# A change to a kernel

A Trainium2 kernel in raw Bass. Each change is traced through the code before it is run; then its result is given, and at the end why.

## The inputs

From the reference program:

~~~python
D_MODEL = 1024
BATCH = 1
SEQ = 512
DEPTH = 1
HEAD_DIM = 64
ATTN_SCALE = HEAD_DIM ** -0.5
SWA_Q_HEADS = 8
SWA_KV_HEADS = 2
SWA_GROUP = SWA_Q_HEADS // SWA_KV_HEADS
SWA_WINDOW = 128
SWA_BLOCK = 128
MOBA_HEADS = 8
MOBA_BLOCK = 256
MOBA_TOPK = 3
MOBA_Q_CHUNK = 32
NUM_BUCKETS = 32
MAX_EXACT = NUM_BUCKETS // 2
MAX_DISTANCE = 2048
N_ATTN_HEADS = SWA_Q_HEADS + MOBA_HEADS
SWA_Q_W = SWA_Q_HEADS * HEAD_DIM
SWA_KV_W = SWA_KV_HEADS * HEAD_DIM
MOBA_W = MOBA_HEADS * HEAD_DIM
N_BRANCHES = 2
IN_WIDTHS = (SWA_Q_W, SWA_KV_W, SWA_KV_W, MOBA_W, MOBA_W, MOBA_W, D_MODEL, D_MODEL)
IN_TOTAL = SWA_Q_W + 2 * SWA_KV_W + 3 * MOBA_W + N_BRANCHES * D_MODEL
D_FF = 4 * D_MODEL
N_MOD = 6
RMS_EPS = 1e-6
DEPTH_2 = 2
CHUNK = 64
N_A = DEPTH_2 // 2
N_B = DEPTH_2 - N_A
CONV_WIDTH = 3
N_HEADS = 16
HEAD_DIM_2 = D_MODEL // N_HEADS
D_FF_2 = -(-8 * D_MODEL // (3 * 256)) * 256
Q_BLOCK = 128
LN_EPS = 1e-5
DEEPNORM_ALPHA = (2.0 * DEPTH_2) ** 0.25
def setup_inputs(seed=0):
    out = dict(first_inputs(seed))
    for name, value in second_inputs(seed + 1).items():
        if name != "x":
            out[name + "_2"] = value
    return out
def setup_inputs(seed=0):
    import zlib
    import numpy as np
    out = dict(_drawn_inputs(seed))
    spreads = {}
    factors = {'norm1_g': 8.0,
     'norm2_g': 3.367,
     'attn_sinks': 64.0,
     'final_g': 2.922,
     'b_ada_2': 4.093,
     'w_ada_kv_2': 2.913,
     'b_ada_kv_2': 8.0,
     'w_k_2': 5.517,
     'w_f_2': 8.0,
     'b_f_2': 8.0,
     'attn_w_q_2': 5.52}
    for name, (base, spread) in spreads.items():
        noise = np.random.default_rng([zlib.crc32(name.encode()), seed]).standard_normal(out[name].shape)
        drawn = base * np.exp(spread * noise) if base else spread * noise
        out[name] = __import__('jax').numpy.asarray(drawn.astype(out[name].dtype))
    for name, factor in factors.items():
        out[name] = (out[name] * factor).astype(out[name].dtype)
    return out
~~~

## The kernel

This version passes the check below. Parts that the changes do not touch are left out, as marked.

~~~python
import math
from contextlib import ExitStack
import numpy as np
import concourse.bass as bass
from concourse import mybir
F = mybir.dt.float32
R = mybir.dt.float32r
ALU = mybir.AluOpType
ACT = mybir.ActivationFunctionType
P = 128
T = 512
D = 1024
KT = D // P
# ... lines 14 to 19 left out
NW = 2
NRAW = 2
# ... lines 22 to 33 left out
SKEW = P * 648
# ... lines 35 to 55 left out
class Signal:
    def __init__(self, sem):
        self.sem, self.n, self.at = sem, 0, {}
    def up(self, *event, by=1):
        self.n += by
        return self.also(*event, by=by)
    def also(self, *event, by=1):
        assert self.at.setdefault(event, self.n) == self.n, event
        return by
# ... lines 65 to 67 left out
    def wait_ge(self, signal, *event):
        if self.counting:
            return
        value = signal.at[event]
        if value > self.met.get(signal.sem.name, 0):
            self.met[signal.sem.name] = value
            self.eng.wait_ge(signal.sem, value)
# ... lines 75 to 81 left out
SLOTS = []
# ... lines 83 to 86 left out
ROLE = {}
# ... lines 88 to 90 left out
def plan_ffn2(l):
    gate, up, down = (f"{w}{l}" for w in ("gate", "up", "down"))
# ... lines 93 to 99 left out
        for hf in range(2):
# ... lines 101 to 108 left out
    for hf in range(2):
# ... lines 110 to 148 left out
def mlp_bank(f, hf):
    return hf if f == 7 else (f + hf) % 2
# ... lines 151 to 171 left out
    kind, slot = job
# ... lines 173 to 271 left out
ADA_SUMS, ADA_LOADS, ADA_REST, ADA_BUF = {}, {}, {}, {}
def stream_ada():
    nxt = ADA_STREAM
    for name, first, hold, end, rate, nbuf in ADA_PARTS:
# ... lines 276 to 295 left out
def build(nc, a, out_t, scratch):
    with ExitStack() as ctx:
# ... lines 298 to 301 left out
        banks = ctx.enter_context(nc.psum_tensor("ps", [P, 8 * T], F))
        psum = [banks[:, T * i:T * (i + 1)] for i in range(8)]
        x_t = sb(ctx, [KT, T], F)
        raw = sb(ctx, [NRAW, 2048], F)
        WH = sb(ctx, [NW, 2048], R)
        WL = sb(ctx, [NW, 2048], R)
# ... lines 308 to 316 left out
        ada_mem, norm_mem = {}, {}
# ... lines 318 to 370 left out
        with ExitStack() as ph:
            Q2 = sb(ph, [16, T], R)
# ... lines 373 to 393 left out
        def ada_buffer(j):
            part, i = ADA_BUF[j]
# ... lines 396 to 404 left out
        col4 = cols[:, 56:64]
        X = [x_t[:, k, :] for k in range(KT)]
        HH = halves(H_t)
        hq = halves(KVt[:, 0:8192].rearrange("p (s k n) -> p s k n", s=2, k=KT))
# ... lines 409 to 414 stand in the diff
        bias_b = [xf[:, 2560:3072], xf[:, 3072:3584]]
        vt_b = X[7]
        AF = xf[:, 2560:3072]
        z1, z2, z3 = (xf[0:32, 512 * i:512 * (i + 1)] for i in range(3))
# ... lines 419 to 469 left out
        def mcol(v, k):
            return mods[:, v * 8 + k:v * 8 + k + 1]
        def slot_view(t, n):
            kt, w = SHAPE[SLOTS[n][0]]
            return t[:, n % NW, :].rearrange("p (kt n) -> p kt n", kt=kt)
        V0, V1 = 6, 12
        def head1(h):
            if h < 8:
                t, g = h // 2, h // 4
                kv = KV1[0]
                return dict(kind="swa", sink=small[:, h:h + 1], q=Qa[:, h, :], qt=("qa", t),
# ... lines 481 to 483 left out
                            r0=64 * (h % 2), s0=64 * g, table=h, width=256)
# ... lines 485 to 522 left out
        mm, = signals("matmul_group_done")
# ... lines 524 to 527 left out
        x_in = signals("x0_landed x1_landed xr0_landed xr1_landed")
# ... lines 529 to 538 left out
        a_evac, a_hi, a_norm, a_exp, a_gate = signals("act_evacuated act_hi_half act_norm_step act_probabilities act_forget")
        d_cols, d_ada, d_lo, d_evac, x_res, d_norm, d_soft, d_fox = signals(
            "dve_columns dve_ada_sum dve_lo_half dve_evacuated residual_added dve_norm_step dve_softmax_step dve_forget")
        p_lo, p_sum, p_ew, p_x, p_zero, p_fox = signals(
# ... lines 543 to 546 left out
        def ada_landed(j):
            part, i = ADA_BUF[j]
# ... lines 549 to 562 left out
        def program_pe(pe, on):
            slot, freed = [0], {}
# ... lines 565 to 569 left out
            def claim(b):
                for signal, event in freed.pop(b, ()):
                    on.wait_ge(signal, *event)
            def mm3(o, wh, wl, xh, xl, first, last):
                pe.matmul(o, wh, xh, start=first, stop=False)
                pe.matmul(o, wh, xl, start=False, stop=False)
                return pe.matmul(o, wl, xh, start=False, stop=last)
            def of_h(site):
                return lambda k: (HH[0][:, k, :], HH[1][:, k, :], [(lows_of(site), (site, k))])
            def highs_first(s, n, src, bset, name):
                hi, lo = slot_view(WH, n), slot_view(WL, n)
                for kt in range(4):
                    xh, xl, ready = src(kt)
                    on.wait_ge(a_hi, name, kt)
                    for i in range(4):
                        if kt == 0:
                            claim(4 * bset + i)
                        pe.matmul(psum[4 * bset + i][:, :], hi[:, kt, blocks[i]], xh, start=kt == 0, stop=False)
                    for i in range(4):
                        pe.matmul(psum[4 * bset + i][:, :], lo[:, kt, blocks[i]], xh, start=False, stop=False)
                    for signal, event in ready:
                        on.wait_ge(signal, *event)
                    for i in range(4):
                        ins = pe.matmul(psum[4 * bset + i][:, :], hi[:, kt, blocks[i]], xl, start=False, stop=False)
# ... lines 594 to 600 stand in the diff
                    if normed and not s:
                        highs_first(s, n, src, bset, normed)
# ... lines 603 to 622 stand in the diff
                            if i == 1 and mid:
                                mid()
# ... lines 625 to 630 stand in the diff
                                    freed[4 * bset + i] = frees(i)
                            if kt == 2 and first:
                                first()
                        if not final:
                            ins.then_inc(mm.sem, mm.up("slot", n))
                        else:
                            mm.also("slot", n)
            def norm_shift(site, spare, signal, *event):
                claim(spare)
                on.wait_ge(signal, *event)
                pe.matmul(psum[spare][:, :], ones, X[0], start=True, stop=True).then_inc(mm.sem, mm.up(site, "shift"))
# ... lines 642 to 646 left out
            def norm_finish(site, layer, acc, rs_last):
                m = norm_mem[site]
                q, d, r = psum[3], psum[7], psum[5]
                idle = site != "n1"
                claim(3)
                if layer:
# ... lines 653 to 665 stand in the diff
                    pe.matmul(d[:, :], ones, m["dsum"], start=True, stop=True).then_inc(mm.sem, mm.up(site, "mean"))
                    freed[7] = [(d_norm, (site, "centred", 7))]
                else:
                    on.wait_ge(acc, "acc", site, 6 if idle else 7)
                    for i, c in enumerate(blocks):
                        ins = pe.matmul(q[:, i:i + 1], m["acc"][:, c], ones[:, 0:1], start=i == 0, stop=not idle,
# ... lines 672 to 679 stand in the diff
                    if idle:
                        idle_products(1)
                freed[3] = [(a_norm, (site, "root"))]
                claim(5)
                on.wait_ge(d_norm, site, "recip")
                for i, c in enumerate(blocks):
# ... lines 686 to 749 left out
            def job_unit(name, n, i, u, bank, site):
                hi, lo = slot_view(WH, n), slot_view(WL, n)
# ... lines 752 to 763 left out
                else:
                    on.wait_ge(lows_of(site), site, u)
                    ins = mm3(psum[bank][:, :], hi[:, u, blocks[i]], lo[:, u, blocks[i]], HH[0][:, u, :], HH[1][:, u, :],
                              u == 0, u == 7)
                if u == 7:
                    ins.then_inc(mm.sem, mm.up("job", n, i))
# ... lines 770 to 785 stand in the diff
                    ins.then_inc(mm.sem, mm.up("op", k))
                    if k % 2:
                        mm.also("slot", n)
                    freed[bank] = [(x_res, ("op", k))]
# ... lines 790 to 814 left out
            on.wait_ge(d_cols, "neg")
# ... lines 816 to 847 left out
            for hf in range(2):
                if hf:
                    gemm_a("w_in", 0, 2304 + 512, 2, of_h("h1"), 0, ("ga", 1), lambda i: [(a_evac, ("ga", 1, i))])
                gemm_a("w_branch_a", 0, 512 * hf, 1, of_a, 1, ("ya", hf), lambda i, hf=hf: [(d_evac, ("ya", hf, i))])
                gemm_a("w_in", 0, 3328 + 512 * hf, 2, of_h("h1"), 0, ("gb", hf), lambda i, hf=hf: [(a_evac, ("gb", hf, i))])
                gemm_a("w_branch_b", 0, 512 * hf, 1, of_b, 1, ("yb", hf), lambda i, hf=hf: [(d_evac, ("yb", hf, i))])
# ... lines 854 to 860 stand in the diff
                if what == "in":
                    gemm_a("w_mlp_in", 0, 512 * f, 2, of_h("h2"), f % 2, ("mi", f), lambda i, f=f: [(a_evac, ("mi", f, i))],
                           normed=None if f else "h2")
                    continue
# ... lines 865 to 871 stand in the diff
            at_end("pe", 3, mm)
            for hf in range(2):
                gemm_a("conv_w_in_2", 0, 1024 + 512 * hf, 2, of_h("h3"), hf, ("gc", hf), lambda i, hf=hf: [(a_evac, ("gc", hf, i))],
                       normed=None if hf else "h3", mid=(lambda: norm_shift("n4", 3, p_x, "n3", 0)) if hf else None)
                gemm_a("conv_w_in_2", 0, 2048 + 512 * hf, 2, of_h("h3"), 1 - hf, ("cv", hf), lambda i, hf=hf: [(d_evac, ("cv", hf, i))])
                gemm_a("conv_w_in_2", 0, 512 * hf, 2, of_h("h3"), hf, ("gb2", hf), lambda i, hf=hf: [(d_evac, ("gb2", hf, i))])
# ... lines 878 to 884 stand in the diff
                l = ROLE[n][0]
                take(*SLOTS[n])
                b = bank_set(n)
                hi, lo = slot_view(WH, n), slot_view(WL, n)
# ... lines 889 to 905 left out
                on.wait_ge(d_in, "lo", l, 3)
# ... lines 907 to 921 left out
            def ffn2(l, site, h):
                def hidden(f, k):
                    return hidden_of(l, f)[:, 0, k % 4, :], hidden_of(l, f)[:, 1, k % 4, :]
                def down4():
                    n = take("C", f"down{l}", 2560, 0)
                    slot_lo(on, n)
                    hi, lo = slot_view(WH, n), slot_view(WL, n)
                    for hf in range(2):
                        for kt in range(2):
                            on.wait_ge(d_lo, "act2", l, 4, kt)
                            for i in range(4):
# ... lines 933 to 937 left out
                                if kt == 1:
                                    ins.then_inc(mm.sem, mm.up("dn", l, 4, hf, i))
# ... lines 940 to 944 left out
                while slot[0] in ROLE and ROLE[slot[0]][0] == l:
                    n = slot[0]
                    what, f, part = ROLE[n][1:]
                    if in_products(n):
                        if (what, f, part) == ("gate", 5, 0):
                            norm_shift(site, 3, x_res, "dn", l, 3, 0)
                        seven_products(n)
                    elif what == "down4":
                        down4()
# ... lines 954 to 960 stand in the diff
            mm.also("end of h4")
            norm_finish("n5", True, d_norm, "times")
            at_end("pe", 5, mm)
            def forget():
                claim(0)
# ... lines 966 to 972 left out
            for hf in range(2):
                gemm_a("attn_w_q_2", 0, 512 * hf, 2, lambda k: (hq[0][:, k, :], hq[1][:, k, :], [(d_lo, ("hq", k))]), hf,
                       ("q2", hf), lambda i, hf=hf: [(d_lo, ("q2", 4 * hf + i))], first=forget if hf else None,
                       normed=None if hf else "hq")
# ... lines 977 to 1025 left out
        def places_of_values(name, bank, pair):
            vv = v_view(kv_of[name])
            src = psum[bank][:, :].rearrange("p (t n) -> p t n", t=2)
# ... lines 1029 to 1042 left out
        def turned_free(on, st, h, g):
            if h:
                last = {"causal": g, "swa": 2 * g + 1}[heads[st][h - 1]["kind"]]
# ... lines 1046 to 1065 left out
        def program_act(act, on):
            slot = [0]
            def convert(n):
# ... lines 1069 to 1071 left out
                act.activation(WH[:, n % NW, :], raw[:, n % NRAW, :], ACT.Copy).then_inc(w_hi.sem, w_hi.up("slot", n))
            def piece(n, c):
# ... lines 1074 to 1077 left out
                act.activation(WH[:, n % NW, s], raw[:, n % NRAW, s], ACT.Copy).then_inc(w_hi.sem, w_hi.up("slot", n, c))
            def take(count):
                for _ in range(count):
                    slot[0] += 1
                    if slot[0] < len(SLOTS) and slot[0] not in PIECED:
                        convert(slot[0])
            def square(site, k, signal, *event):
# ... lines 1085 to 1090 stand in the diff
                dst = m["sq"][(k - 1) % 2] if k else m["acc"]
                act.activation(dst, X[k], ACT.Square).then_inc(a_norm.sem, a_norm.up(site, "sq", k))
            def root(site, layer, eps):
                v, q = col4[:, 0:4], psum[3]
                if layer:
                    on.wait_ge(mm, site, "means")
                    act.activation(col4[:, 4:8], psum[1][:, 0:4], ACT.Square).then_inc(a_norm.sem, a_norm.up(site, "squared"))
                    on.wait_ge(d_norm, site, "var")
                    act.activation(v, v, ACT.Sqrt, bias=eps).then_inc(a_norm.sem, a_norm.up(site, "root"))
                else:
                    on.wait_ge(mm, site, "sums")
                    act.activation(v, q[:, 0:4], ACT.Sqrt, bias=eps).then_inc(a_norm.sem, a_norm.up(site, "root"))
            def shift(site, spare):
                on.wait_ge(mm, site, "shift")
                act.activation(norm_mem[site]["s"], psum[spare][:, :], ACT.Copy, scale=8.0).then_inc(
                    a_norm.sem, a_norm.up(site, "shift"))
            def modulate(site, name, k, src, A, B, fold, dst):
# ... lines 1108 to 1110 left out
                on.wait_ge(d_cols, *fold)
                on.wait_ge(d_norm, site, "times", k)
                if name in H_FREE:
                    on.wait_ge(mm, H_FREE[name])
                act.activation(dst[0][:, k, :], src, ACT.Identity, bias=B[:, k:k + 1], scale=A[:, k:k + 1]).then_inc(
# ... lines 1116 to 1118 left out
                act.activation(b, src, ACT.Identity, bias=B[:, k:k + 1], scale=A[:, k:k + 1]).then_inc(
                    a_norm.sem, a_norm.up(site, "mod", name, k))
# ... lines 1121 to 1123 left out
            def normed(site, name, A, B, fold, src=None):
# ... lines 1125 to 1139 left out
            def evacuate(name, n, i, bank):
# ... lines 1141 to 1145 left out
                    act.activation(sg_b[k], psum[bank][:, :], ACT.Copy).then_inc(a_evac.sem, a_evac.up("gate", k))
# ... lines 1147 to 1149 left out
                else:
                    kv_free(on, name)
                    on.wait_ge(mm, "job", n, i)
                    src, hi, lo = places_of_values(name, bank, i)
# ... lines 1154 to 1162 left out
            def attention(st, tiles_done, turns_done):
                tile, turn = tiles_done, turns_done
                for step in moved(stage_steps[st], ACT_MOVES[st]):
# ... lines 1166 to 1182 left out
                    elif what == "t":
                        h, g = step[1:]
                        src, hi, lo = weights_turned(st, h, g, 2 + turn % 2)
# ... lines 1186 to 1323 left out
            def ffn2(l, site):
# ... lines 1325 to 1347 left out
                for n in sorted(n for n in ROLE if ROLE[n][0] == l):
                    what, f, part = ROLE[n][1:]
# ... lines 1350 to 1385 left out
                                a_turn.sem, a_turn.up("hi", l, i))
# ... lines 1387 to 1460 left out
        def program_dve(dve, on):
# ... lines 1462 to 1465 left out
                    w_lo_d.sem, w_lo_d.up("slot", n))
# ... lines 1467 to 1471 left out
                    ins.then_inc(w_lo_d.sem, w_lo_d.up("slot", n))
# ... lines 1473 to 1495 left out
            def silu(which, *parts):
                on.wait_ge(a_norm, "silu", which)
# ... lines 1498 to 1502 left out
            def mod_bias(col0, n, vcol):
                ada_summed(on, ada_columns(col0, n)[-1])
                on.wait_ge(vec_in, "landed")
                dve.tensor_tensor(mods[:, col0:col0 + n], mods[:, col0:col0 + n], vec[:, vcol:vcol + n], ALU.add).then_inc(
                    d_cols.sem, d_cols.up("mod", col0))
            def fold(name, A, B, v_shift, v_scale, g, b, *mod):
                on.wait_ge(d_cols, "mod", *mod)
                dve.scalar_tensor_tensor(out=A, in0=mod8(v_scale), scalar=1.0, in1=g, op0=ALU.add, op1=ALU.mult)
                if b is None:
                    dve.tensor_copy(B, mod8(v_shift)).then_inc(d_cols.sem, d_cols.up("fold", name))
                    return
                dve.scalar_tensor_tensor(out=B, in0=mod8(v_scale), scalar=1.0, in1=b, op0=ALU.add, op1=ALU.mult).then_inc(
                    d_cols.sem, d_cols.up("scale", name))
                on.wait_ge(d_cols, "scale", name)
                dve.tensor_tensor(B, B, mod8(v_shift), ALU.add).then_inc(d_cols.sem, d_cols.up("fold", name))
            def scaled_cols(name, A, B, g, b, *x_done):
                on.wait_ge(*x_done)
                dve.tensor_scalar(A, g, ALPHA, None, ALU.mult)
                dve.tensor_scalar(B, b, ALPHA, None, ALU.mult).then_inc(d_cols.sem, d_cols.up("x", name))
            def residual(k, bank, gate, mod, event, *before):
                on.wait_ge(*before)
                on.wait_ge(d_cols, "mod", mod)
# ... lines 1525 to 1535 stand in the diff
                if k > 1:
                    on.wait_ge(d_norm, "acc", site, k - 1)
                dve.tensor_tensor(m["acc"], m["acc"], m["sq"][(k - 1) % 2], ALU.add).then_inc(
                    d_norm.sem, d_norm.up("acc", site, k))
            def shift(site, *before):
                on.wait_ge(a_norm, site, "shift")
                for k in range(KT):
                    on.wait_ge(*before[k])
                    dve.tensor_tensor(X[k], X[k], norm_mem[site]["s"], ALU.subtract).then_inc(
                        d_norm.sem, d_norm.up(site, "shifted", k))
            def roots(site, layer):
                v = col4[:, 0:4]
                if layer:
                    on.wait_ge(a_norm, site, "squared")
                    on.wait_ge(mm, site, "sums")
                    dve.tensor_tensor(v, psum[3][:, 0:4], col4[:, 4:8], ALU.subtract).then_inc(
                        d_norm.sem, d_norm.up(site, "var"))
                on.wait_ge(a_norm, site, "root")
                dve.reciprocal(v, v).then_inc(d_norm.sem, d_norm.up(site, "recip"))
            def low(site, name, k):
                bufs, order = norm_buffers(site), HALVES[site]
                b, dst = bufs[order.index((name, k)) % len(bufs)], HALVES_OF.get(name, HH)
                on.wait_ge(a_norm, site, "mod", name, k)
                dve.tensor_tensor(dst[1][:, k, :], b, dst[0][:, k, :].bitcast(F), ALU.subtract).then_inc(
                    d_lo.sem, d_lo.up(name, k))
            def normed(site, name, layer=False, tm=None, x_before=None):
                def centre(k):
                    on.wait_ge(mm, site, "mean")
                    on.wait_ge(*x_before(k))
                    dve.tensor_tensor(X[k], X[k], psum[7][:, :], ALU.subtract).then_inc(
                        d_norm.sem, d_norm.up(site, "centred", k))
# ... lines 1567 to 1603 left out
            def evacuate(name, i, bank):
# ... lines 1605 to 1610 left out
                else:
                    src, hi, lo = places_of_values(name, bank, i)
# ... lines 1613 to 1643 left out
            def attention(st, tiles_done, turns_done):
                tile, turn, scored = tiles_done, turns_done, 0
                for step in moved(stage_steps[st], DVE_MOVES[st]):
# ... lines 1647 to 1658 left out
                    elif what == "t":
                        h, g = step[1:]
                        src, hi, lo = weights_turned(st, h, g, 2 + turn % 2)
# ... lines 1662 to 1682 left out
                dve.tensor_tensor(mods[:, r], mods[:, r], vec[:, r], ALU.add).then_inc(d_cols.sem, d_cols.up("mod", "scale", j))
# ... lines 1684 to 1688 left out
                    dve.tensor_tensor(X[k], X[k], psum[5][:, :], ALU.mult).then_inc(d_norm.sem, d_norm.up("n1", "times", k))
# ... lines 1690 to 1743 left out
            for hf in range(2):
                if hf:
                    mod_bias(24, 16, VCOL["ada_b"] + 24)
                    fold("h2", cA, cB, 3, 4, vec8("norm2_g"), None, 24)
                take(2)
                for i in range(4):
# ... lines 1750 to 1755 stand in the diff
            roots("n2", False)
            normed("n2", "h2", tm=norm_mem["n2"]["tm"])
            for j in ADA_REST["branch"]:
                ada_sum(j)
# ... lines 1760 to 1763 left out
            for what, f in MLP_ORDER:
# ... lines 1765 to 1779 left out
                end = f == 7
                if end:
# ... lines 1782 to 1784 left out
                    dve.memset(cD, 0.0).then_inc(d_cols.sem, d_cols.up("x", "n3"))
                    fold("h3", cE, cF, V0, V0 + 1, vec8("final_g"), None, 48)
                for hf in range(2):
# ... lines 1788 to 1792 left out
                        mod_bias(40 + 4 * hf, 4, VCOL["ada_b"] + 40 + 4 * hf)
                    if hf == 0 and not end:
                        sums_at(n)
                    for i in range(4):
# ... lines 1797 to 1802 stand in the diff
                            add("n3", k - 1)
            roots("n3", False)
            normed("n3", "h3", x_before=lambda k: (x_res, "mo", 7, k))
            for j in ADA_REST["mlp"]:
# ... lines 1807 to 1836 left out
            fold("h4", cA, cB, V0 + 3, V0 + 4, vec8("ln1_g_2"), vec8("ln1_b_2"), 48)
            scaled_cols("n4", cC, cD, vec8("ln1_g_2"), vec8("ln1_b_2"), p_x, "n3", 7)
            for hf in range(2):
                take(2)
                for i in range(4):
# ... lines 1842 to 1853 stand in the diff
                ada_sum(j)
            at_end("dve", 4, d_ada if ADA_REST["conv"] else d_lo)
            def ffn2(l, site, mod, x_before, before):
                V = 6 + 6 * l
                def raw_lo(n, part):
                    on.wait_ge(w_hi, "raw", n, part)
                    dve.tensor_tensor(raw_part(WL, n, part), raw_part(raw, n, part), raw_part(WH, n, part).bitcast(F),
                                      ALU.subtract).then_inc(w_lo_d.sem, w_lo_d.up("raw", n, part))
# ... lines 1862 to 1877 left out
                def first(n):
                    on.wait_ge(a_evac, "first product", n)
                    on.wait_ge(mm, "product", n, 6)
                    if ROLE[n][1] == "up":
                        on.wait_ge(a_hi, "act2", l, *(ROLE[UP_BEFORE[n]][2:] if UP_BEFORE[n] is not None else (0, 3)))
                    dve.tensor_tensor(joined(n)[:, 0:512].rearrange("p (a n) -> p a n", a=2), doubled(first_b[l]),
                                      two_regions(bank_set(n), 1, 2), ALU.add).then_inc(d_join.sem, d_join.up("first", n))
                def second(n):
                    on.wait_ge(mm, "product", n, 7)
                    on.wait_ge(d_join, "first", n)
# ... lines 1888 to 1903 left out
                def hidden_lo(n):
                    f, p = ROLE[n][2:]
                    on.wait_ge(a_hi, "act2", l, f, p)
                    hi, lo = (hidden_of(l, f)[:, s, 2 * p:2 * p + 2, :].rearrange("p a n -> p (a n)") for s in range(2))
# ... lines 1908 to 1918 left out
                def down(f, k, bank):
                    if f == 0:
                        last = (p_x, x_before, k)
                    elif f == 4:
                        last = (d_norm, site, "shifted", k)
                    else:
                        last = (x_res, "dn", l, f - 1, k)
                    residual(k, bank, mcol(V + 5, k), mod, ("dn", l, f, k // 4, k % 4), *last).then_inc(
                        x_res.sem, x_res.up("dn", l, f, k))
# ... lines 1928 to 1932 left out
                            d_norm.sem, d_norm.up(site, "shifted", k))
                for n in sorted(n for n in ROLE if ROLE[n][0] == l):
                    what, f, part = ROLE[n][1:]
# ... lines 1936 to 1963 left out
                    if (what, f, part) == ("up", 0, 0):
                        for i in (0, 2, 1, 3):
                            on.wait_ge(a_turn, "hi", l, i)
                            dve.tensor_tensor(turned_t[l][:, 1, i, :, :], turned_f[l][:, i, :, :],
                                              turned_t[l][:, 0, i, :, :].bitcast(F), ALU.subtract).then_inc(
                                d_in.sem, d_in.up("lo", l, i))
# ... lines 1970 to 1984 left out
                                d_evac.sem, d_evac.up("up", l, 0, i))
                            low_half(hidden_t[l][:, 1, i, :], b, hidden_t[l][:, 0, i, :], "act2", l, 0, i)
                    if what == "down4":
                        for k in range(KT):
                            down(4, k, k)
                    if what == "down":
# ... lines 1991 to 2003 stand in the diff
            def last_dn(l, site):
                return lambda k: (x_res, "dn", l, 5, k)
            def fox_cols():
                g2, b2 = vec8("ln2_g_2"), vec8("ln2_b_2")
# ... lines 2008 to 2010 left out
                on.wait_ge(p_x, "n4", 7)
# ... lines 2012 to 2031 left out
            on.wait_ge(mm, "end", "q")
# ... lines 2033 to 2041 left out
            dve.scalar_tensor_tensor(out=z3, in0=z3, scalar=2.0, in1=e1, op0=ALU.add, op1=ALU.mult).then_inc(
                d_fox.sem, d_fox.up("gate"))
            on.wait_ge(d_fox, "gate")
# ... lines 2045 to 2051 left out
            dve.tensor_tensor(z3, fr, fhi[0:32, :].bitcast(F), ALU.subtract).then_inc(d_fox.sem, d_fox.up("lo"))
            on.wait_ge(d_fox, "lo")
# ... lines 2054 to 2063 left out
            on.wait_ge(a_gate, "bf", 0)
            attention(2, 4, 0)
            at_end("dve", 6, d_lo)
            fold("h6", cA, cB, V1 + 3, V1 + 4, vec8("ln1_g_2", 1), vec8("ln1_b_2", 1), 96)
            scaled_cols("n6", cC, cD, vec8("ln1_g_2", 1), vec8("ln1_b_2", 1), p_x, "n5", 7)
# ... lines 2069 to 2074 stand in the diff
                    add("n6", k - 1)
            project(0, 6)
            take(1)
            shift("n6", (x_res, "op", 0), *[(keep_in[k // 2], "landed") for k in range(1, KT)])
            take(1)
            for k, bank in ((1, 7), (2, 0), (3, 1)):
                project(k, bank)
            for k, bank in ((4, 2), (5, 4)):
                project(k, bank)
# ... lines 2084 to 2091 stand in the diff
            ffn2(1, "n7", 96, "n6", None)
            def centre(k):
                dve.tensor_tensor(X[k], X[k], psum[7][:, :], ALU.subtract).then_inc(
                    d_norm.sem, d_norm.up("n7", "centred", k))
            on.wait_ge(mm, "n7", "mean")
            on.wait_ge(x_res, "dn", 1, 5, 7)
            for k in (0, 1, 2, 5):
                centre(k)
            on.wait_ge(a_norm, "n7", "rs")
            for k, ahead in ((0, 6), (1, 7), (2, 3), (3, 4), (4, None)):
                on.wait_ge(d_norm, "n7", "centred", k)
                dve.tensor_tensor(X[k], X[k], psum[5][:, :], ALU.mult).then_inc(d_norm.sem, d_norm.up("n7", "times", k))
                if ahead:
                    centre(ahead)
        def program_pool(pool, on):
            slot, last_piece = [0], []
            def piece(n, c):
# ... lines 2109 to 2111 left out
                pool.tensor_tensor(WL[:, n % NW, s], raw[:, n % NRAW, s], WH[:, n % NW, s].bitcast(F), ALU.subtract).then_inc(
                    w_lo_p.sem, w_lo_p.up("slot", n, c))
# ... lines 2114 to 2122 left out
            def ada_load(j):
# ... lines 2124 to 2126 left out
                signal = ada_landed(j)
                pool.dma_start(ada_buffer(j).rearrange("p (a k) -> p a k", a=2),
                               a[name][row:row + 256, :].rearrange("(a p) k -> p a k", p=P)).then_inc(
                    signal.sem, signal.up("landed", j, by=16))
# ... lines 2131 to 2135 left out
                    pool.tensor_tensor(d, d, X[k], ALU.add).then_inc(p_sum.sem, p_sum.up("dsum", site, k))
                else:
                    pool.tensor_copy(d, X[k]).then_inc(p_sum.sem, p_sum.up("dsum", site, k))
# ... lines 2139 to 2147 left out
            def start(st, h):
                if st == 1:
# ... lines 2150 to 2154 left out
                    src = bass.AP(tensor=skew.tensor, offset=hd["table"] * SKEW + P - 1, ap=[[pitch, P], [1, hd["width"]]])
                    signal = bias_in[h % 2]
# ... lines 2157 to 2197 left out
                pool.tensor_tensor(HH[1][:, k, :], norm_buffers("n1")[k % 2], HH[0][:, k, :].bitcast(F), ALU.subtract).then_inc(
                    p_lo.sem, p_lo.up("h1", k))
# ... lines 2200 to 2225 left out
                wf_in.sem, wf_in.up("landed", by=16))
# ... lines 2227 to 2341 left out
        def program_sp(sp, on):
            slot = [0]
            def load(n):
                kind, w, r0, c0 = SLOTS[n]
                kt, nn = SHAPE[kind]
                signal = raw_in[n % NRAW]
# ... lines 2348 to 2353 left out
                    signal.sem, signal.up("landed", n, by=16))
            def ada_load(j):
                name, row = ADA[j][0], ADA[j][1]
                signal = ada_landed(j)
                part, i = ADA_BUF[j]
# ... lines 2359 to 2365 left out
                    signal.sem, signal.up("landed", j, by=16))
# ... lines 2367 to 2379 left out
                    x_in[hf].sem, x_in[hf].up("landed", by=16))
# ... lines 2381 to 2405 left out
                    x_in[2 + hf].sem, x_in[2 + hf].up("landed", by=16))
# ... lines 2407 to 2422 left out
                    keep_in[j].sem, keep_in[j].up("landed", by=16))
# ... lines 2424 to 2436 left out
        for signal in every:
# ... lines 2438 to 2454 left out
def kernel(**inputs):
# ... lines 2456 to 2487 left out
    scratch = {"table": nc.dram_tensor("bias_rows", (16, ROW), F, kind="Internal").ap(),
               "skew": nc.dram_tensor("skew", (16, SKEW), F, kind="Internal").ap(),
# ... lines 2490 to 2493 left out
~~~

## The check

Each version is built for the chip and then run in the instruction-level simulator with its race detector on. The run must end, and the outputs must be finite and agree with the reference within bounds. A version can fail by a data race, a semaphore race, a deadlock, NaN or inf, wrong values, a read of memory that it has not written, or a refusal by the build. The simulator fills memory that was never written with NaN and refuses most reads of bytes that still belong to an earlier tile.

## Change 1, to the kernel above

~~~diff
--- before.py
+++ after.py
@@ -409,6 +409,8 @@
         xf = x_t[:, :, :].rearrange("p k n -> p (k n)")
         cs_first = banks[:, T:3 * T]
         blocks = [slice(i * P, (i + 1) * P) for i in range(4)]
+        token_halves = [slice(0, 256), slice(256, T)]
+        LAST_BANK = 2
         skew, table = scratch["skew"], scratch["table"]
         x_keep = scratch["x"][:, :].rearrange("(kt p) n -> p kt n", p=P)
         sp_b = [xf[:, 0:1280], xf[:, 1280:2560]]
@@ -594,7 +596,7 @@
                 ins.then_inc(mm.sem, mm.up("slot", n))
             def of_tile(t, name, *more):
                 return lambda k: (t[:, 0, k, :], t[:, 1, k, :], [(d_lo, (name, *more, k))])
-            def gemm_a(w, r0, c0, nslots, src, bset, key, frees, last="i", mid=None, first=None, normed=None):
+            def gemm_a(w, r0, c0, nslots, src, bset, key, frees, last="i", mid=None, first=None, normed=None, halved=False):
                 for s in range(nslots):
                     n = take("A", w, r0 + 512 * s, c0)
                     slot_lo(on, n)
@@ -603,20 +605,32 @@
                         continue
                     hi, lo = slot_view(WH, n), slot_view(WL, n)
                     final = s == nslots - 1
-                    def tile(i, kt, begin, end):
+                    def tile(i, kt, begin, end, h=None):
                         xh, xl, ready = src(kt)
                         for signal, event in ready:
                             on.wait_ge(signal, *event)
                         if kt == 0:
-                            claim(4 * bset + i)
+                            claim(LAST_BANK if h else 4 * bset + i)
                         c = blocks[i]
+                        if h is not None:
+                            t = token_halves[h]
+                            return mm3(psum[LAST_BANK if h else 4 * bset + i][:, t], hi[:, kt % 4, c], lo[:, kt % 4, c],
+                                       xh[:, t], xl[:, t], begin, end)
                         return mm3(psum[4 * bset + i][:, :], hi[:, kt % 4, c], lo[:, kt % 4, c], xh, xl, begin, end)
                     ks = range(4 * s, 4 * s + 4)
                     if final and last == "i":
                         for i in range(4):
-                            for kt in ks:
-                                ins = tile(i, kt, kt == 0, kt == ks[3])
-                            ins.then_inc(mm.sem, mm.up(*key, i))
+                            if i == 3 and halved:
+                                for h in range(2):
+                                    for kt in ks:
+                                        ins = tile(i, kt, kt == 0, kt == ks[3], h)
+                                    ins.then_inc(mm.sem, mm.up(*key, i, h))
+                                mm.also(*key, i)
+                                freed[LAST_BANK] = frees(i)
+                            else:
+                                for kt in ks:
+                                    ins = tile(i, kt, kt == 0, kt == ks[3])
+                                ins.then_inc(mm.sem, mm.up(*key, i))
                             if i == 3:
                                 mm.also("slot", n)
                             freed[4 * bset + i] = frees(i)
@@ -625,6 +639,10 @@
                     else:
                         for kt in ks:
                             for i in range(4):
+                                if halved and i == 3:
+                                    tile(i, kt, kt == 0, False, 0)
+                                    ins = tile(i, kt, kt == 0, False, 1)
+                                    continue
                                 ins = tile(i, kt, kt == 0, final and kt == ks[3])
                                 if final and kt == ks[3]:
                                     ins.then_inc(mm.sem, mm.up(*key, i))
@@ -653,13 +671,13 @@
                     if idle:
                         idle_products(3)
                     claim(1)
-                    on.wait_ge(acc, "dsum", site)
                     for i, c in enumerate(blocks):
+                        on.wait_ge(acc, "dsum", site, i // 2)
                         ins = pe.matmul(psum[1][:, i:i + 1], m["dsum"][:, c], ones[:, 0:1], start=True, stop=True)
                     ins.then_inc(mm.sem, mm.up(site, "means"))
                     freed[1] = [(a_norm, (site, "squared"))]
-                    on.wait_ge(acc, "acc", site, 7)
                     for i, c in enumerate(blocks):
+                        on.wait_ge(acc, "acc", site, 7, i // 2)
                         ins = pe.matmul(q[:, i:i + 1], m["acc"][:, c], ones[:, 0:1], start=True, stop=True)
                     ins.then_inc(mm.sem, mm.up(site, "sums"))
                     claim(7)
@@ -672,8 +690,8 @@
                                         skip_group_check=True)
                     if idle:
                         idle_products(1)
-                        on.wait_ge(a_norm, site, "sq", 7)
                         for i, c in enumerate(blocks):
+                            on.wait_ge(a_norm, site, "sq", 7, i // 2)
                             ins = pe.matmul(q[:, i:i + 1], m["sq"][0][:, c], ones[:, 0:1], start=False, stop=True,
                                             skip_group_check=True)
                     ins.then_inc(mm.sem, mm.up(site, "sums"))
@@ -770,16 +788,26 @@
                     freed[bank] = job_frees(name, i)
                     if i == 1:
                         mm.also("slot", n)
-            def o_unit(n, k, kt, bank):
+            def o_unit(n, k, kt, bank, t=slice(0, T)):
                 if kt == 0:
                     slot_lo(on, n)
                     claim(bank)
                 for h in (2 * kt, 2 * kt + 1):
                     on.wait_ge(d_lo, "out", 2, h)
                 c = blocks[k % 2]
-                return mm3(psum[bank][:, :], slot_view(WH, n)[:, kt, c], slot_view(WL, n)[:, kt, c], Q2[:, 2 * kt, :],
-                           Q2[:, 2 * kt + 1, :], kt == 0, kt == 7)
+                return mm3(psum[bank][:, t], slot_view(WH, n)[:, kt, c], slot_view(WL, n)[:, kt, c], Q2[:, 2 * kt, t],
+                           Q2[:, 2 * kt + 1, t], kt == 0, kt == 7)
             def o_tile(n, k, kts, bank):
+                if k == 7:
+                    for h, t in enumerate(token_halves):
+                        b = LAST_BANK if h else bank
+                        for kt in kts:
+                            ins = o_unit(n, k, kt, b, t)
+                        ins.then_inc(mm.sem, mm.up("op", k, h))
+                        freed[b] = [(x_res, ("op", k))]
+                    mm.also("op", k)
+                    mm.also("slot", n)
+                    return
                 for kt in kts:
                     ins = o_unit(n, k, kt, bank)
                 if kts[-1] == 7:
@@ -854,7 +882,7 @@
             mm.also("end of h1")
             for hf in range(2):
                 gemm_a("w_out", 0, 512 * hf, 2, of_tile(MG, "mg"), hf, ("wo", hf),
-                       lambda i, hf=hf: [(x_res, ("wo", 4 * hf + i))], "i" if hf else "k")
+                       lambda i, hf=hf: [(x_res, ("wo", 4 * hf + i))], "i" if hf else "k", halved=hf == 1)
             norm_finish("n2", False, d_norm, "times")
             at_end("pe", 2, mm)
             for what, f in MLP_ORDER:
@@ -865,7 +893,8 @@
                 for hf in range(2):
                     gemm_a("w_mlp_out", 512 * f, 512 * hf, 1,
                            lambda k, f=f: (AC3[f % 2][:, 0, k % 4, :], AC3[f % 2][:, 1, k % 4, :], [(d_lo, ("act", f, k % 4))]),
-                           mlp_bank(f, hf), ("mo", f, hf), lambda i, f=f, hf=hf: [(x_res, ("mo", f, 4 * hf + i))])
+                           mlp_bank(f, hf), ("mo", f, hf), lambda i, f=f, hf=hf: [(x_res, ("mo", f, 4 * hf + i))],
+                           halved=f == 7 and hf == 1)
                 mm.also("used", "act", f)
             mm.also("end of h2")
             norm_finish("n3", False, d_norm, "times")
@@ -878,7 +907,7 @@
             mm.also("end of h3")
             for hf in range(2):
                 gemm_a("conv_w_out_2", 0, 512 * hf, 2, of_tile(YC, "yc"), hf, ("co", hf),
-                       lambda i, hf=hf: [(x_res, ("co", 4 * hf + i))])
+                       lambda i, hf=hf: [(x_res, ("co", 4 * hf + i))], halved=hf == 1)
             norm_finish("n4", True, d_norm, "times")
             at_end("pe", 4, mm)
             def seven_products(n):
@@ -954,7 +983,7 @@
                     else:
                         gemm_a(f"down{l}", SLOTS[n][2], 512 * part, 1,
                                lambda k: (*hidden(f, k), [(d_lo, ("act2", l, f, k % 4))]), part, ("dn", l, f, part),
-                               lambda i: [(x_res, ("dn", l, f, 4 * part + i))], "ki"[part])
+                               lambda i: [(x_res, ("dn", l, f, 4 * part + i))], "ki"[part], halved=f == 5 and part == 1)
                         if part:
                             mm.also("used", "act2", l, f)
             ffn2(0, "n5", "h4")
@@ -1085,6 +1114,14 @@
                 m = norm_mem[site]
                 if k == 5:
                     act.activation(cols[:, 4:5], rmse, ACT.Sqrt)
+                if k == 7 and site != "n1":
+                    for h, t in enumerate(token_halves):
+                        on.wait_ge(signal, *event, h)
+                        on.wait_ge(d_norm, "acc", site, 5)
+                        act.activation(norm_mem[site]["sq"][0][:, t], X[7][:, t], ACT.Square).then_inc(
+                            a_norm.sem, a_norm.up(site, "sq", 7, h))
+                    a_norm.also(site, "sq", 7)
+                    return
                 on.wait_ge(signal, *event)
                 if k >= 3:
                     on.wait_ge(d_norm, "acc", site, k - 2)
@@ -1525,11 +1562,25 @@
                 on.wait_ge(mm, *event)
                 return dve.scalar_tensor_tensor(out=X[k], in0=psum[bank][:, :], scalar=gate, in1=X[k], op0=ALU.mult,
                                                 op1=ALU.add)
-            def sum7(site, *event):
-                d = norm_mem[site]["dsum"]
-                on.wait_ge(x_res, *event)
-                on.wait_ge(p_sum, "dsum", site, 6)
-                dve.tensor_tensor(d, d, X[7], ALU.add).then_inc(d_norm.sem, d_norm.up("dsum", site))
+            def last_tile(site, layer, bank, gate, mod, event, key, *x_done):
+                m = norm_mem[site]
+                on.wait_ge(*x_done)
+                on.wait_ge(d_cols, "mod", mod)
+                for h, t in enumerate(token_halves):
+                    x = X[7][:, t]
+                    on.wait_ge(mm, *event, h)
+                    dve.scalar_tensor_tensor(out=x, in0=psum[LAST_BANK if h else bank][:, t], scalar=gate, in1=x, op0=ALU.mult,
+                                             op1=ALU.add).then_inc(x_res.sem, x_res.up(*key, h))
+                    if layer:
+                        on.wait_ge(x_res, *key, h)
+                        on.wait_ge(p_sum, "dsum", site, 6)
+                        dve.tensor_tensor(m["dsum"][:, t], m["dsum"][:, t], x, ALU.add).then_inc(
+                            d_norm.sem, d_norm.up("dsum", site, h))
+                        on.wait_ge(a_norm, site, "sq", 7, h)
+                        on.wait_ge(d_norm, "acc", site, 6)
+                        dve.tensor_tensor(m["acc"][:, t], m["acc"][:, t], m["sq"][0][:, t], ALU.add).then_inc(
+                            d_norm.sem, d_norm.up("acc", site, 7, h))
+                x_res.also(*key)
             def add(site, k):
                 m = norm_mem[site]
                 on.wait_ge(a_norm, site, "sq", k)
@@ -1750,6 +1801,8 @@
                     k = 4 * hf + i
                     if k == 7:
                         add("n2", 6)
+                        last_tile("n2", False, 7, mcol(2, 7), 16, ("wo", 1, 3), ("wo", 7), x_in[3], "landed")
+                        continue
                     residual(k, k, mcol(2, k), 16, ("wo", hf, i), x_in[2 + hf], "landed").then_inc(x_res.sem, x_res.up("wo", k))
                     if 2 <= k < 7:
                         add("n2", k - 1)
@@ -1797,6 +1850,8 @@
                         k = 4 * hf + i
                         if end and k == 7:
                             add("n3", 6)
+                            last_tile("n3", False, 4 * mlp_bank(7, 1) + 3, mcol(5, 7), 44, ("mo", 7, 1, 3), ("mo", 7, 7), x_res, "mo", 6, 7)
+                            continue
                         residual(k, 4 * mlp_bank(f, hf) + i, mcol(5, k), 40 + 4 * hf, ("mo", f, hf, i), x_res,
                                  *(("mo", f - 1, k) if f else ("wo", k))).then_inc(x_res.sem, x_res.up("mo", f, k))
                         if end and 2 <= k < 7:
@@ -1842,12 +1897,12 @@
                     k = 4 * hf + i
                     if k == 7:
                         add("n4", 6)
+                        last_tile("n4", True, 7, mcol(V0 + 2, 7), 48, ("co", 1, 3), ("co", 7), d_norm, "n4", "shifted", 7)
+                        continue
                     residual(k, k, mcol(V0 + 2, k), 48, ("co", hf, i), d_norm, "n4", "shifted", k).then_inc(
                         x_res.sem, x_res.up("co", k))
                     if 2 <= k < 7:
                         add("n4", k - 1)
-            sum7("n4", "co", 7)
-            add("n4", 7)
             roots("n4", True)
             normed("n4", "h4", True, x_before=lambda k: (x_res, "co", k))
             for j in ADA_REST["conv"]:
@@ -1991,13 +2046,14 @@
                         for k in range(4 * part, 4 * part + 4):
                             if f == 5 and k == 7:
                                 add(site, 6)
+                                last_tile(site, True, 7, mcol(V + 5, 7), mod, ("dn", l, 5, 1, 3), ("dn", l, 5, 7),
+                                          x_res, "dn", l, 4, 7)
+                                continue
                             down(f, k, k)
                             if f == 5 and 2 <= k < 7:
                                 add(site, k - 1)
                             if f == 5 and k == 5 and slot[0] < len(SLOTS):
                                 convert_half(slot[0], 0)
-                sum7(site, "dn", l, 5, 7)
-                add(site, 7)
                 if slot[0] < len(SLOTS):
                     convert_half(slot[0], 1)
                 roots(site, True)
@@ -2069,6 +2125,8 @@
             def project(k, bank):
                 if k == 7:
                     add("n6", 6)
+                    last_tile("n6", True, bank, mcol(V1 + 2, 7), 96, ("op", 7), ("op", 7), d_norm, "n6", "shifted", 7)
+                    return
                 residual(k, bank, mcol(V1 + 2, k), 96, ("op", k),
                          *((d_norm, "n6", "shifted", k) if k else (keep_in[0], "landed"))).then_inc(x_res.sem, x_res.up("op", k))
                 if 2 <= k < 7:
@@ -2084,8 +2142,6 @@
             take(1)
             for k, bank in ((6, 6), (7, 0)):
                 project(k, bank)
-            sum7("n6", "op", 7)
-            add("n6", 7)
             roots("n6", True)
             normed("n6", "h6", True, x_before=lambda k: (x_res, "op", k) if k else (d_norm, "n6", "shifted", 0))
             at_end("dve", 7, d_lo)
~~~

### Trace

1. Hunks in order.
- Names `token_halves` (0:256, 256:512) and `LAST_BANK = 2` are added.
- `gemm_a` gains `halved`: tile i=3 becomes two 256-column groups, half 0 in bank `4*bset+3` and half 1 in bank 2, with `mm` events `(*key, 3, h)`.
- `norm_finish` waits per half on `dsum`, `acc` 7 and `sq` 7.
- `o_unit` and `o_tile` split k=7 into a half in its own bank and a half in bank 2.
- `halved` is passed for w_out, w_mlp_out f=7, conv_w_out_2 and down f=5, always for the second half of the features.
- ACT `square` does k=7 by halves, except at n1.
- DVE `sum7` and `add(site, 7)` go; `last_tile` replaces the k=7 residual at n2 to n7, and at n4 to n7 these two as well.

2. Accumulation bits. Could half 1's `start` clear half 0's group? The Trainium skill's PSUM page says `first_mm` clears the bits of the whole 2 KiB bank. Half 0 of w_out hf=1 sits in bank 7 and half 1 in bank 2. In slot s=0, kt=0 starts each group in its own bank. In s=1, `ks` is 4..7, so `kt == 0` is false and both accumulate. The last kt passes `end` true. Separate banks keep the two groups apart.

3. Who else holds bank 2 at that moment? At w_out hf=1, kt=0, i=3, h=1, `claim(LAST_BANK)` pops the entry left by hf=0, i=2: `(x_res, ("wo", 2))`. DVE raises that in hf=0 after `mm ("wo",0,2)`, which PE has already issued, so PE waits on nothing ahead of itself.
- co: the entry is `("co", 2)`. It needs n4 shifted 2, whose shift matmul is issued inside the earlier `conv_w_in_2` gemm through `mid`.
- mo f=7: `mlp_bank(7, 0)` is 0 and `mlp_bank(7, 1)` is 1, so bank 2 comes from `("mo", 7, 2)` and half 0 uses bank 7. DVE's `4 * mlp_bank(7, 1) + 3` is also 7.
- dn f=5: part 0 uses banks 0..3, part 1 uses 4..7, entry `("dn", l, 5, 2)`.
- op: DVE's list puts k=4 in bank 2, k=6 in 6 and k=7 in 0. Half 1 claims 2, which waits for op 4, projected before 7.

4. The loops of `gemm_a`. Non-final branch: for i=3, `tile(..., 0)` then `ins = tile(..., 1)`, then `continue`. Besides the whole-tile call, that skips only the final-slot increment and its `freed` entry. After the loop, `ins` is the half-1 matmul of kt=3 and carries `("slot", n)`. TensorE matmuls complete in program order, so the slot is free then. Would `halved` with `last == "k"` lose the `(*key, 3)` events? w_out uses "i" for hf=1, dn uses "ki"[1] = "i", the others default to "i". That combination never arises.

5. Events. `mm.up("wo",1,3,0)`, `mm.up("wo",1,3,1)`, then `mm.also("wo",1,3)` has the value of half 1. `mm.also("slot", n)` follows with the same value. In `last_tile`, `x_res.up(*key, 0)`, `x_res.up(*key, 1)` and finally `x_res.also(*key)`; only `d_norm` moves between, so the whole-tile event means both halves. The key `("mo",7,7,h)` has four parts while other mo keys have three; `("dn",l,5,7,h)` has five against four. No tuple repeats, so the assert in `also` holds.

6. Freeing of banks. `freed[7]` and `freed[2]` both hold `frees(3)`, the whole-tile event. `norm_finish` claims 7 before the mean matmul, so DVE's read of bank 7 is over. The next gemm claims 2 and waits for half 1. While DVE reads half 0 in bank 7 (bank 0 at n6), PE writes bank 2: no shared bank.

7. Does `last_tile` keep the waits of the residual it replaces? n2 passes `x_in[3], "landed"` and mod 16; n3 passes `x_res, "mo", 6, 7` and mod 44; n4 and n6 pass their shifted 7; dn passes `x_res, "dn", l, 4, 7`, as `down` picks for f=5. Gates match too: `mcol(2,7)`, `mcol(5,7)`, `mcol(V0+2,7)`, `mcol(V+5,7)`, `mcol(V1+2,7)`.

8. The removed waits. `sum7` waited x_res and p_sum dsum 6; both stand in `last_tile`, x_res per half, which covers the same-engine read after write of X[7]. `add(site,7)` waited sq 7 and acc 6; both stand, with acc 6 raised by `add(site, 6)` just before. Buffer: k=7 squares into `sq[(7-1)%2]` = `sq[0]`, and `last_tile` reads `sq[0]`. Its earlier reader is add 5, and ACT waits `"acc", site, 5`, the old k-2.

9. Is there a cycle DVE, ACT, DVE? For h=0 DVE raises x_res half 0 and dsum half 0, then waits sq (7,0). ACT needs x_res (7,0) and acc 5, both raised. Then h=1: DVE waits mm half 1, which PE reaches without DVE beyond the bank-2 claim. ACT may first wait for a slot of this gemm, and PE frees that alone too. No cycle in the printed lines.

10. The norm sums. Blocks 0,1 are columns 0:256 and i//2 = 0; blocks 2,3 are columns 256:512 and i//2 = 1. PE reads dsum or acc half 0 while DVE writes half 1: disjoint bytes. In the non-layer case acc is waited through 6, and sq[0] is read block by block after its half. n1 is not `idle`, so it never asks for `("sq",7,h)`, and `square` also excludes n1. Names agree: `d_norm.up("dsum", site, h)` and `d_norm.up("acc", site, 7, h)`.

11. Later writes of X[7]. Centring waits `mm (site, "mean")`, behind acc (7,1), behind ACT's square of half 1. At n2 the multiply follows the root, which follows sums and sq (7,1), so both halves of the residual are complete.

12. `o_tile` for k=7. Looping `kts` twice is right if it is called with all eight. With `kts` split over two calls of `o_tile` the event `("op",7,0)` would be raised twice and the assert would stop the build. The calls are left out, so no fault can be asserted.

13. Idle products. `idle_products(3)` runs before `claim(1)`, and its body is left out. If it wrote bank 2 without a claim, it would meet DVE's read of half 1. The printed lines show banks 3, 1, 7 and 5 for the norm and no unclaimed use of bank 2. This stays open.

14. Operand legality. Each matmul has N=256 within one bank, ACT and DVE operands are step-1 fp32 slices, and DVE takes one PSUM input. `Q2[:, 2 * kt, t]` lies within [16, T]. All legal. Remaining readers of the old `("acc", site, 7)` or `("dsum", site)` in printed lines: `norm_finish` alone, updated; the non-layer form keeps its `acc` wait at 6, or 7 for n1.

15. Weighing. No printed line yields a fault. The riskiest new access is half 1 in bank 2, closed by `claim(LAST_BANK if h else 4 * bset + i)` before and by `freed[LAST_BANK] = frees(i)` after. The remaining risk is in unseen lines (idle products, `o_tile` calls, `square` calls). The forecast is a pass.

Verdict before the run: it passes the check (chance of passing: 82 in 100).

### Result

The version passed the check.

## Why change 1 passed

A near version failed with a data race:

~~~text
PsumBankConflict: PSUM bank conflict (core 0): DVE READ(ps) and the earlier PE WRITE(ps) both use PSUM bank 7, partitions 0-31, and nothing orders them: the earlier instruction is PE instruction #1782 and engine DVE is only synchronized with PE instructions through #1770.
Prior Instruction I-2623 :  PE Matmult out=[dt.float32@ps_set+3840:[[4096, 128], [1, 256]]] in=[dt.float32r@t41_set+3840:[[8192, 128], [1, 256]], dt.float32r@t4_set+1920:[[4096, 128], [1, 128]]] start_tensor_calc=False stop_tensor_calc=True tile_size=(128, 128) tile_position=(0, 0)  update:S[matmul_group_done]++1
[cut]
~~~

From that version to this one:

~~~diff
--- before.py
+++ after.py
@@ -411,4 +411,5 @@
         blocks = [slice(i * P, (i + 1) * P) for i in range(4)]
         token_halves = [slice(0, 256), slice(256, T)]
+        LAST_BANK = 2
         skew, table = scratch["skew"], scratch["table"]
         x_keep = scratch["x"][:, :].rearrange("(kt p) n -> p kt n", p=P)
@@ -605,21 +606,26 @@
                     hi, lo = slot_view(WH, n), slot_view(WL, n)
                     final = s == nslots - 1
-                    def tile(i, kt, begin, end, t=slice(0, T)):
+                    def tile(i, kt, begin, end, h=None):
                         xh, xl, ready = src(kt)
                         for signal, event in ready:
                             on.wait_ge(signal, *event)
                         if kt == 0:
-                            claim(4 * bset + i)
+                            claim(LAST_BANK if h else 4 * bset + i)
                         c = blocks[i]
-                        return mm3(psum[4 * bset + i][:, t], hi[:, kt % 4, c], lo[:, kt % 4, c], xh[:, t], xl[:, t], begin, end)
+                        if h is not None:
+                            t = token_halves[h]
+                            return mm3(psum[LAST_BANK if h else 4 * bset + i][:, t], hi[:, kt % 4, c], lo[:, kt % 4, c],
+                                       xh[:, t], xl[:, t], begin, end)
+                        return mm3(psum[4 * bset + i][:, :], hi[:, kt % 4, c], lo[:, kt % 4, c], xh, xl, begin, end)
                     ks = range(4 * s, 4 * s + 4)
                     if final and last == "i":
                         for i in range(4):
                             if i == 3 and halved:
-                                for h, t in enumerate(token_halves):
+                                for h in range(2):
                                     for kt in ks:
-                                        ins = tile(i, kt, kt == 0, kt == ks[3] and (nslots == 1 or h == 1), t)
+                                        ins = tile(i, kt, kt == 0, kt == ks[3], h)
                                     ins.then_inc(mm.sem, mm.up(*key, i, h))
                                 mm.also(*key, i)
+                                freed[LAST_BANK] = frees(i)
                             else:
                                 for kt in ks:
@@ -634,4 +640,8 @@
                         for kt in ks:
                             for i in range(4):
+                                if halved and i == 3:
+                                    tile(i, kt, kt == 0, False, 0)
+                                    ins = tile(i, kt, kt == 0, False, 1)
+                                    continue
                                 ins = tile(i, kt, kt == 0, final and kt == ks[3])
                                 if final and kt == ks[3]:
@@ -791,10 +801,11 @@
                 if k == 7:
                     for h, t in enumerate(token_halves):
+                        b = LAST_BANK if h else bank
                         for kt in kts:
-                            ins = o_unit(n, k, kt, bank, t)
+                            ins = o_unit(n, k, kt, b, t)
                         ins.then_inc(mm.sem, mm.up("op", k, h))
+                        freed[b] = [(x_res, ("op", k))]
                     mm.also("op", k)
                     mm.also("slot", n)
-                    freed[bank] = [(x_res, ("op", k))]
                     return
                 for kt in kts:
@@ -1559,5 +1570,5 @@
                     x = X[7][:, t]
                     on.wait_ge(mm, *event, h)
-                    dve.scalar_tensor_tensor(out=x, in0=psum[bank][:, t], scalar=gate, in1=x, op0=ALU.mult,
+                    dve.scalar_tensor_tensor(out=x, in0=psum[LAST_BANK if h else bank][:, t], scalar=gate, in1=x, op0=ALU.mult,
                                              op1=ALU.add).then_inc(x_res.sem, x_res.up(*key, h))
                     if layer:
~~~

The riskiest point is the moment when DVE reads half 0 of the last tile. It waits only for `mm (*event, 0)`, and PE is then already issuing half 1. What keeps this safe is `claim(LAST_BANK if h else 4 * bset + i)` with `psum[LAST_BANK if h else bank][:, t]`: half 1 is built in bank 2, while DVE reads bank 7 (bank 0 at n6). The claim of bank 2 waits for its last residual reader, and `freed[LAST_BANK] = frees(i)` guards the next user.

The near version put both halves in `psum[4 * bset + i][:, t]`. Its message names a PE write at element 3840 = 7·512 + 256, which is half 1 of bank 7, against a DVE read of bank 7. DVE was synchronized through #1770 and the write is #1782. The gap of 12 is four kt times the three products of `mm3`, so the named write is half 1's last matmul. The moving operand's offset 3840 is likely kt 7 in a two-slot GEMM; the printed message does not name the site.

Disjoint columns do not help. The message and the Trainium skill's PSUM page both forbid two engines in one bank and quadrant without order.

On a chip. No chip run of this version is shown, and a pass in the simulator leaves that open.

The trace in hindsight. The forecast was right. Step 6 decided it: while DVE reads half 0, "PE writes bank 2: no shared bank". Steps 2 and 3 back it with the separate accumulation groups and the claim of bank 2. Steps 12 and 13 rested on left-out lines: the `o_tile` calls, where a `kts` split over two calls would trip the assert, and the body of `idle_products`. Step 9 covered only the printed lines, and step 15 listed the unseen `square` calls. The passing run settles these for the checker: no assert, no deadlock, no unclaimed use of bank 2 reported.

To carry over. When a PSUM tile is split so that one engine drains the first part while PE still writes the second, check that the parts lie in different banks (or quadrants), since disjoint columns give no protection. Then check that the borrowed bank is claimed before its first write and freed only after its last read.
